# A change to a kernel

A Trainium2 kernel in raw Bass. Each change is traced through the code before it is run; then its result is given, and at the end why.

## The inputs

From the reference program:

~~~python
D_MODEL = 1024
BATCH = 1
SEQ = 512
DEPTH = 1
CHUNK = 64
N_LEFT_CHUNKS = 8
BAND = (N_LEFT_CHUNKS + 1) * CHUNK
HEAD_DIM = 64
N_HEADS_A = 8
N_HEADS_B = 8
WIDTH_A = N_HEADS_A * HEAD_DIM
WIDTH_B = N_HEADS_B * HEAD_DIM
POOL_WINDOWS = (2, 4, 8, 16)
N_POOL_GROUPS = len(POOL_WINDOWS)
POOL_GROUP_DIM = D_MODEL // 8
WIDTH_C = N_POOL_GROUPS * POOL_GROUP_DIM
N_BRANCHES = 3
MAX_REL_DIST = 2 * CHUNK
REL_TABLE = MAX_REL_DIST + CHUNK
D_FF = 2816
CONV_WIDTH = 3
Q_BLOCK = 128
EPS = 1e-6
IN_SIZES = (WIDTH_A, WIDTH_A, WIDTH_A, WIDTH_B, WIDTH_B, WIDTH_B, WIDTH_C,
            N_BRANCHES * D_MODEL)
IN_COLS = sum(IN_SIZES)
IN_SPLITS = [int(v) for v in np.cumsum(IN_SIZES)[:-1]]
kernel_name = "hybrid_chunk_causal_gated_branches"
_drawn_inputs = setup_inputs
def setup_inputs(seed: int = 0) -> dict:
    key = jax.random.key(seed)
    ks = jax.random.split(key, 20)
    f32 = jnp.float32
    n = lambda k, shape, s: jax.random.normal(k, shape, f32) * s
    L = DEPTH
    return {
        "x": n(ks[0], (BATCH, SEQ, D_MODEL), 1.0),
        "norm_mix": 1.0 + n(ks[1], (L, D_MODEL), 0.05),
        "w_in": n(ks[2], (L, D_MODEL, IN_COLS), D_MODEL ** -0.5),
        "b_gate": n(ks[3], (L, N_BRANCHES * D_MODEL), 0.1),
        "q_norm_a": 1.0 + n(ks[4], (L, HEAD_DIM), 0.05),
        "k_norm_a": 1.0 + n(ks[5], (L, HEAD_DIM), 0.05),
        "rel_bias_a": n(ks[6], (L, N_HEADS_A, REL_TABLE), 0.5),
        "w_pool": n(ks[7], (L, N_POOL_GROUPS, POOL_GROUP_DIM, POOL_GROUP_DIM), POOL_GROUP_DIM ** -0.5),
        "pool_scale": 1.0 + n(ks[8], (L, WIDTH_C), 0.1),
        "w_branch_a": n(ks[9], (L, WIDTH_A, D_MODEL), WIDTH_A ** -0.5),
        "w_branch_b": n(ks[10], (L, WIDTH_B, D_MODEL), WIDTH_B ** -0.5),
        "w_branch_c": n(ks[11], (L, WIDTH_C, D_MODEL), WIDTH_C ** -0.5),
        "w_out": n(ks[12], (L, D_MODEL, D_MODEL), D_MODEL ** -0.5),
        "norm_ffn": 1.0 + n(ks[13], (L, D_MODEL), 0.05),
        "w_up": n(ks[14], (L, D_MODEL, 2 * D_FF), D_MODEL ** -0.5),
        "conv_w": n(ks[15], (L, CONV_WIDTH, 2 * D_FF), CONV_WIDTH ** -0.5),
        "conv_b": n(ks[16], (L, 2 * D_FF), 0.02),
        "w_down": n(ks[17], (L, D_FF, D_MODEL), D_FF ** -0.5),
    }
def setup_inputs(seed=0):
    import zlib
    import numpy as np
    out = dict(_drawn_inputs(seed))
    spreads = {}
    factors = {'q_norm_a': 8.0, 'k_norm_a': 8.0, 'conv_b': 4.229}
    for name, (base, spread) in spreads.items():
        noise = np.random.default_rng([zlib.crc32(name.encode()), seed]).standard_normal(out[name].shape)
        drawn = base * np.exp(spread * noise) if base else spread * noise
        out[name] = __import__('jax').numpy.asarray(drawn.astype(out[name].dtype))
    for name, factor in factors.items():
        out[name] = (out[name] * factor).astype(out[name].dtype)
    return out
~~~

## The kernel

This version passes the check below. Parts that the changes do not touch are left out, as marked.

~~~python
import concourse.bass as bass
from concourse import mybir
from contextlib import ExitStack
FP32 = mybir.dt.float32
F32R = mybir.dt.float32r
ACT = mybir.ActivationFunctionType
ALU = mybir.AluOpType
P = 128
S = 512
TT = S // P
D = 1024
KD = D // P
HD = 64
PAIRS = 4
WB = 512
KB = WB // P
FF = 2816
KF = FF // P
EPS = 1e-6
REL = 192
REL_ROW = 640
MASKED = -1e30
WINDOWS = (2, 4, 8, 16)
GROUPS = (3, 2, 1, 0)
UNIT = KD * P
Q_A, K_A, V_A, Q_B, K_B, V_B, U_C, GATE = 0, 4, 8, 12, 16, 20, 24, 28
N_QK0 = 0
N_VA = 2
N_VB = 6
N_SLOT = 10
N_MERGE = N_SLOT + 4 * 8 + 2
N_OUT = N_MERGE + 3 * KD
N_UP = N_OUT + KD
N_DOWN = N_UP + 2 * KF
N_END = N_DOWN + KF
S_OFF = (896, 1024, 512, 0)
T_OFF = (0, 512, 1024, 896)
SCORES = 1280
PROJ = (0, 1)
HEAD = (5, 2)
V_A_BANKS = (2, 3, 4, 5)
V_B_BANKS = (6, 7, 0, 1)
PAR_BANK = 6
MIX = 4
def build(nc, x, norm_mix, w_in, b_gate, q_norm_a, k_norm_a, rel_bias_a, w_pool, pool_scale,
          w_branch_a, w_branch_b, w_branch_c, w_out, norm_ffn, w_up, conv_w, conv_b, w_down, out):
    ctx = ExitStack()
    with ctx:
        def sb(name, shape, dt=FP32):
            return ctx.enter_context(nc.sbuf_tensor(name, shape, dt))
        def sem(name):
            return ctx.enter_context(nc.semaphore(name))
        def region(kb, *specs):
            with ExitStack() as scope:
                if kb:
                    scope.enter_context(nc.sbuf_tensor(f"below_{specs[0][0]}", [P, 256 * kb], FP32))
                return [scope.enter_context(nc.sbuf_tensor(n, s, d)) for n, s, d in specs]
        w_raw = sb("w_raw", [P, 2, UNIT])
        w_hi = sb("w_hi", [P, 2, UNIT], F32R)
        w_lo = sb("w_lo", [P, 2, UNIT], F32R)
# ... lines 61 to 80 left out
        def pcol(where, i):
            t, c = where
            return par[:, t, c + i:c + i + 1] if isinstance(i, int) else par[:, t, bass.ds(i + c, 1)]
# ... lines 84 to 107 left out
        x_re, m_hi, m_lo, oc_hi, oc_lo = region(
            64, ("x_re", [P, TT, D], FP32), ("m_hi", [P, KD, S], F32R), ("m_lo", [P, KD, S], F32R),
            ("oc_hi", [P, KB, S], F32R), ("oc_lo", [P, KB, S], F32R))
        mg, = region(136, ("mg", [P, 4, S], FP32))
        x1, = region(0, ("x1", [P, TT, D], FP32))
# ... lines 113 to 117 left out
        a_hi, a_lo = region(124, ("a_hi", [P, 2, S], F32R), ("a_lo", [P, 2, S], F32R))
        out_sb, = region(92, ("out_sb", [P, 8, S], FP32))
        ps = ctx.enter_context(nc.psum_tensor("ps", [P, 8, S], FP32))
        frow_dram = nc.dram_tensor("rel_bias_rows", (8, REL_ROW), FP32, kind="Internal").ap()
# ... lines 122 to 162 left out
        x1_acc, x1_ready, x1_t_done, h2_hi, h2_lo = (sem("x1_acc"), sem("x1_ready"), sem("x1_t_done"), sem("h2_hi"),
                                                     sem("h2_lo"))
# ... lines 165 to 171 left out
        bank_done, out_ready, out_stored = sem("bank_done"), sem("out_ready"), sem("out_stored")
        block = ctx.enter_context(nc.Block())
        def r32(ap):
            return ap.bitcast(FP32)
        def own(h):
            return slice(HD * h, HD * h + HD)
        def segs():
            return [(qt, S_OFF[qt], P * (qt + 1)) for qt in (3, 2, 1, 0)]
        def seg2(qt):
            return S_OFF[qt] + (0, 1, 2, 3)[(3, 2, 0, 1).index(qt)]
# ... lines 182 to 189 left out
        out_v = out[0].rearrange("(t p) (h d) -> p t h d", p=P, h=2)
        @block.sync
        def _(sp):
            for t in range(TT):
                sp.dma_start(x_in[:, t, :], xw[:, t, :]).then_inc(x_landed[t], 16)
                if t == 0:
                    sp.dma_start(g_row[:, :], norm_mix[0].rearrange("(k c) -> k c", c=P)).then_inc(gmix_landed, 16)
            def load(n, slot, halves):
                if not (isinstance(n, int) and n < 2):
                    sp.wait_ge(lo_ready, n - 1)
                for i, src in enumerate(halves):
                    k, c = src.shape[1], src.shape[-1]
                    dst = w_raw[:, slot, i * k * c:(i + 1) * k * c].rearrange("p (k c) -> p k c", k=k)
                    sp.dma_start(dst, src).then_inc(w_landed[slot], 16)
            def cols(n, slot, view, j):
                load(n, slot, [view[:, 0:4, j, :], view[:, 4:8, j, :]])
            def values(n0, c0):
                for u in range(4):
                    load(n0 + u, u % 2, [win_c[:, 2 * u + i:2 * u + i + 1, c0:c0 + WB] for i in range(2)])
            cols(N_QK0, 0, win_v, Q_A)
            cols(N_QK0 + 1, 1, win_v, K_A)
            sp.wait_ge(rows_zero, 1)
            for src, (t, c), n in ((conv_w[0, 0], CW0, 44), (conv_w[0, 1], CW1, 44), (b_gate[0], BG, 24),
                                   (norm_ffn[0], GF, 8), (conv_w[0, 2], CW2, 44),
                                   (conv_b[0], CB, 44), (pool_scale[0], PSC, 4)):
                sp.dma_start(rows[c:c + n, t, :], src.rearrange("(r c) -> r c", c=P)).then_inc(rows_landed, 16)
            for src, (t, c) in ((q_norm_a, GQ), (k_norm_a, GK)):
                for i in range(2):
                    sp.dma_start(rows[c:c + 1, t, i * HD:(i + 1) * HD], src[:, :]).then_inc(rows_landed, 16)
            sp.dma_start(frow[:, 1, 0:REL], rel_bias_a[0]).then_inc(rel_landed, 16)
            values(N_VA, V_A * P)
            values(N_VB, V_B * P)
            def slot(s, qj, kj):
                b = N_SLOT + 4 * s
                cols(b, 0, win_v, qj)
                cols(b + 1, 1, win_v, kj)
                cols(b + 2, 0, win_v, GATE + 2 * s)
                cols(b + 3, 1, win_v, GATE + 2 * s + 1)
# ... lines 228 to 234 left out
            for i, g in enumerate(GROUPS):
                cols(b + i, i % 2, win_v, U_C + g)
            sp.wait_ge(negmax_ready, 8 * TT)
            sp.dma_start(wp_raw[:, :, :], w_pool[0].rearrange("g c e -> c g e")).then_inc(wp_landed, 16)
            for i in range(2):
                cols(b + 4 + i, i, win_v, GATE + 14 + i)
            with sp.Fori(0, KD // 2) as mm:
                for i in range(2):
# ... lines 243 to 246 left out
                    load(n + 2, i, [wc_v[:, 0:2, m, :], wc_v[:, 2:4, m, :]])
            sp.wait_ge(pl_ready, 4)
            sp.dma_start(x_re[:, :, :], xw).then_inc(xre_landed, 16)
            with sp.Fori(0, KD // 2) as kk:
                for i in range(2):
                    load(kk * 2 + (N_OUT + i), i, [wo_v[:, bass.ds(kk * 2 + i, 1), h, :] for h in range(2)])
            with sp.Fori(0, KF) as j:
                cols(j * 2 + N_UP, 0, wu_v, j)
                cols(j * 2 + (N_UP + 1), 1, wu_v, j + KF)
            with sp.Fori(0, KF // 2) as kk:
                for i in range(2):
                    load(kk * 2 + (N_DOWN + i), i, [wd_v[:, bass.ds(kk * 2 + i, 1), h, :] for h in range(2)])
            for b8 in range(8):
                sp.wait_ge(out_ready, b8 + 1)
                sp.dma_start(out_v[:, b8 // 2, b8 % 2, :], out_sb[:, b8, :]).then_inc(out_stored, 16)
            sp.wait_ge(out_stored, 8 * 16)
        @block.gpsimd
        def _(pool):
            pool.memset(rows[:, :, :], 0.0).then_inc(rows_zero, 1)
            pool.memset(ident[:, :], 0.0).then_inc(const_step, 1)
            pool.memset(r32(ones_all[:, :]), 1.0)
            pool.memset(eps[:, :], EPS)
            pool.memset(masked[:, 0, :], MASKED)
            pool.memset(masked[:, 1, :], 0.0)
            pool.memset(ident_b[:, :], 0.0)
# ... lines 272 to 280 left out
            pool.wait_ge(lo_ready, N_QK0 + 1)
            pool.tensor_tensor(w_lo[:, 1, :], w_raw[:, 1, :], r32(w_hi[:, 1, :]), ALU.subtract).then_inc(lo_ready, 1)
            pool.wait_ge(frow_ready, 3)
            pool.dma_start(frow_dram[:, :], frow[:, 0, :]).then_inc(frow_stored, 16)
            pool.wait_ge(frow_stored, 16)
            windows = bass.AP(frow_dram.tensor, 0, [[REL_ROW, 8], [1, P], [1, S]])
            def bias_load(hh, h):
                if not (isinstance(hh, int) and hh < 2):
                    pool.wait_ge(negmax_ready, hh * 4 - 4)
                pool.dma_start(bias_rev[:, h, :], windows[hh, :, :]).then_inc(bias_landed, 16)
                pool.wait_ge(bias_landed, hh * 16 + 16)
                pool.tensor_tensor(bias_rev[0:HD, h, 0:HD], masked[0:HD, 0, :], masked[0:HD, 1, :], ALU.add)\
                    .then_inc(bias_ready, 1)
            bias_load(0, 0)
            bias_load(1, 1)
            def newton_k(pair):
                pool.wait_ge(expq_done, pair * 2 + 2)
                pool.tensor_tensor(nt[:, 1, :], rn[:, 1, :], rn[:, 1, :], ALU.mult).then_inc(newton_step, 1)
                pool.wait_ge(newton_step, pair + 1)
                pool.tensor_tensor(nt[:, 1, :], nt[:, 1, :], sq[:, 1, :], ALU.mult).then_inc(rn_ready, 1)
            def o_split_lo(s, h):
                pool.wait_ge(o_hi_ready, s * 2 + h + 1)
                pool.tensor_tensor(o_lo[own(h), s, :], o_sum[own(h), h, :], r32(o_hi[own(h), s, :]), ALU.subtract)\
                    .then_inc(o_lo_ready, 1)
                pool.wait_ge(o_lo_ready, s * 2 + h + 1)
# ... lines 306 to 348 left out
        def _(act_e):
            a = act_e
            act = nc.scalar.activation
            def hi(n, slot):
                a.wait_ge(w_landed[slot], ((n // 2 + 1) * 32) if isinstance(n, int) else 0)
                if not (isinstance(n, int) and n < 2):
                    a.wait_ge(unit_done, n - 1)
                act(w_hi[:, slot, :], w_raw[:, slot, :], ACT.Copy).then_inc(hi_ready, 1)
            def hi_at(n, slot, half):
                a.wait_ge(w_landed[slot], half * 32 + 32)
                a.wait_ge(unit_done, n - 1)
                act(w_hi[:, slot, :], w_raw[:, slot, :], ACT.Copy).then_inc(hi_ready, 1)
# ... lines 361 to 375 left out
            def after(n):
                hi(n + 2, n % 2)
            def proj_a(t, i, bank, used, prev):
                a.wait_ge(unit_done, used)
                if prev:
                    a.wait_ge(qk_lo_ready, t - 1)
                act(qk_raw[:, i, :], ps[:, bank, :], ACT.Copy).then_inc(proj_raw, 1)
                act(sq[:, i, :], ps[:, bank, :], ACT.Square).then_inc(proj_sq, 1)
            def norms_a(t, bank):
                for i in range(2):
                    a.wait_ge(ss_done, t + (i + 1))
                    act(sq[:, i, :], ps[:, bank + i, :], ACT.Identity, scale=1.0 / HD, bias=eps[:, :])\
                        .then_inc(ms_done, 1)
                for i in range(2):
                    a.wait_ge(ms_done, t + (i + 1))
                    act(rn[:, i, :], sq[:, i, :], ACT.Ln).then_inc(lnq_done, 1)
                for i in range(2):
                    a.wait_ge(lnq_done, t + (i + 1))
                    act(rn[:, i, :], rn[:, i, :], ACT.Exp, scale=-0.5).then_inc(expq_done, 1)
            def hat_hi(t, i):
                a.wait_ge(hat_ready, t + 1)
                act(qk_hi[:, i, :], qk_raw[:, i, :], ACT.Copy).then_inc(qk_hi_ready, 1)
# ... lines 398 to 429 left out
            def v_split_hi(s, v, pair):
                if not (isinstance(s, int) and s == 0):
                    a.wait_ge(pv_done, s * 2)
                for h in range(2):
                    last = act(v_st[:, h, :, own(h)], v[:, :, bass.ds(pair * P + h * HD, HD)], ACT.Copy)
                last.then_inc(v_hi_ready, 1)
            def pt_split_hi(s, h, first):
                a.wait_ge(t_done, s * 2 + h + 1)
                if not first:
                    a.wait_ge(pv_done, s * 2 + h)
                flat = ps[:, HEAD[h]:HEAD[h] + 3, :].rearrange("p b c -> p (b c)")[:, 0:SCORES]
                act(pt_hi[:, :], flat, ACT.Copy).then_inc(pt_hi_ready, 1)
            def o_part(s, h):
                a.wait_ge(pv_done, s * 2 + h + 1)
                if not (isinstance(s, int) and s == 0):
                    a.wait_ge(o_lo_ready, s * 2 + (h - 1))
                act(o_sum[own(1 - h), h, :], ps[own(1 - h), HEAD[h], :], ACT.Copy).then_inc(o_part_ready, 1)
            def o_split_hi(s, h):
                a.wait_ge(o_sum_ready, s * 2 + h + 1)
                act(o_hi[own(h), s, :], o_sum[own(h), h, :], ACT.Copy).then_inc(o_hi_ready, 1)
            def gate_store(g, bank, used):
                a.wait_ge(unit_done, used)
                dst = gates[:, g, :]
                act(dst, ps[:, bank, :], ACT.Identity, bias=pcol(BG, g)).then_inc(gate_stored, 1)
# ... lines 454 to 523 left out
            attn_probs(s, 1, "B")
            def u_store(i, bank):
                a.wait_ge(unit_done, b + i + 1)
                if i == 0:
                    a.wait_ge(u_init, 1)
                act(u_pad[:, GROUPS[i], 16:16 + S], ps[:, bank, :], ACT.Copy).then_inc(u_stored, 1)
            u_store(0, PROJ[0])
            hi_at(b + 2, 0, half + 1)
# ... lines 532 to 539 left out
            def pl_hi_split(i):
                a.wait_ge(pl_ready, i + 1)
                if i >= 2:
                    a.wait_ge(mix_done, i - 1)
                act(pl_hi[:, i % 2, :], pl[:, :], ACT.Copy).then_inc(pl_hi_ready, 1)
            def oc_split_hi(i):
                a.wait_ge(mix_done, i + 1)
                g = GROUPS[i]
                act(oc_hi[:, g, :], ps[:, MIX + i, :], ACT.Copy, scale=pcol(PSC, g)).then_inc(oc_hi_ready, 1)
# ... lines 549 to 576 left out
                    hi_at(n + 2, i, h3 + ((N_MERGE + 3 * i + 2) // 2))
                    hi_at(n + 3, 1 - i, h3 + ((N_MERGE + 3 * i + 3) // 2))
                    a.wait_ge(unit_done, n + 2)
                    act(mg[:, 3, :], ps[:, 4 * i + 2, :], ACT.Sigmoid, bias=pcol(BG, m + 2 * KD)).then_inc(sig_c, 1)
                    hi_at(n + 4, i, h3 + ((N_MERGE + 3 * i + 4) // 2))
                    a.wait_ge(mg_ready, m + 1)
                    act(m_hi[:, m, :], mg[:, 0, :], ACT.Copy).then_inc(m_hi_ready, 1)
            a.preload_act_table_set("natural_log_exp_and_others")
            def x1_square(t):
                a.wait_ge(x1_ready, t + 1)
                act(sq_x1[:, :], x1[:, t, :], ACT.Square, accum_out=tok[:, 0, t:t + 1]).then_inc(x1_ssq, 1)
                a.wait_ge(x1_ssq, t + 1)
            for u in range(2, KD):
                hi(N_OUT + u, u % 2)
            hi(N_UP, 0)
            x1_square(0)
            x1_square(1)
            hi(N_UP + 1, 1)
            for k in range(KD):
# ... lines 596 to 603 left out
            hi(N_UP + 2, 0)
            a.wait_ge(r_in_psum, 1)
            act(r_ffn[:, :], ps[:, 4, :], ACT.Copy).then_inc(r_ready, 1)
            def up(jj, first):
                for i in range(2):
                    j = jj * 2 + i
                    n = jj * 4 + (N_UP + 2 * i)
                    for gv in range(2):
                        e = 2 * i + gv
                        if not (first and e == 0):
                            hi_at(n + gv + 2, gv, jj * 2 + (N_UP // 2 + i + 1))
                        a.wait_ge(cin_ready, jj * 4 + (e + 1))
                        if not first:
                            a.wait_ge(act_ready, jj * 2 + (i - 1))
                        act(conv_out[:, e, :], conv_in[:, e, 2:2 + S], ACT.Identity, scale=pcol(CW2, j + KF * gv),
                            bias=pcol(CB, j + KF * gv)).then_inc(tap_init, 1)
                    a.wait_ge(conv_done, jj * 4 + (2 * i + 1))
                    act(sg[:, i, :], conv_out[:, 2 * i, :], ACT.Sigmoid).then_inc(sg_ready, 1)
            def a_split(k, slot, first):
                a.wait_ge(act_ready, k + 1)
                if not first:
                    a.wait_ge(unit_done, k + (N_DOWN - 1))
                act(a_hi[:, slot, :], act_sb[:, k, :], ACT.Copy).then_inc(a_hi_ready, 1)
            up(0, True)
            with a.Fori(1, KF // 2 - 1) as jj:
                up(jj, False)
            a_split(0, 0, True)
            a_split(1, 1, True)
            up(KF // 2 - 1, False)
            with a.Fori(0, KF // 2 - 1) as kk:
                for i in range(2):
                    hi_at(kk * 2 + (N_DOWN + i + 2), i, kk + (N_DOWN // 2 + 1))
                    a_split(kk * 2 + (i + 2), i, False)
        @block.vector
        def _(d):
            v = nc.vector
            def lo(n, slot):
                d.wait_ge(hi_ready, n + 1)
                v.tensor_tensor(w_lo[:, slot, :], w_raw[:, slot, :], r32(w_hi[:, slot, :]), ALU.subtract)\
                    .then_inc(lo_ready, 1)
            v.memset(ones_heads[:, :], 0.0).then_inc(heads_step, 1)
            d.wait_ge(heads_step, 1)
            v.memset(ones_heads[0:HD, 0:HD], 1.0)
# ... lines 647 to 649 left out
            for t in range(TT):
                ms, r, c = tok[:, 1, t:t + 1], tok[:, 3, t:t + 1], tok[:, 4, t:t + 1]
                d.wait_ge(ssq_done, t + 1)
                v.tensor_scalar(ms, tok[:, 0, t:t + 1], 1.0 / D, EPS, ALU.mult, ALU.add).then_inc(tok_step, 1)
                d.wait_ge(exp0_done, t + 1)
                d.wait_ge(tok_step, 2 * t + 1)
                v.scalar_tensor_tensor(out=c, in0=r, scalar=ms, in1=r, op0=ALU.mult, op1=ALU.mult).then_inc(tok_step, 1)
                d.wait_ge(tok_step, 2 * t + 2)
                v.tensor_scalar(c, c, -0.5, 1.5, ALU.mult, ALU.add).then_inc(rstd_ready, 1)
                d.wait_ge(rstd_ready, t + 1)
                v.tensor_scalar(x_scaled[:, t, :], x_in[:, t, :], r, c, ALU.mult, ALU.mult).then_inc(xs_ready, 1)
# ... lines 661 to 666 left out
            d.wait_ge(rel_landed, 16)
            v.tensor_scalar(frow[:, 0, 64:64 + REL], frow[:, 1, 0:REL], 8.0, None, ALU.mult).then_inc(frow_ready, 1)
            d.wait_ge(frow_ready, 1)
            v.tensor_copy(frow[:, 0, 0:64], frow[:, 0, 64:65].to_broadcast([8, 64])).then_inc(frow_ready, 1)
            v.tensor_copy(frow[:, 0, 64 + REL:], frow[:, 0, 63 + REL:64 + REL].to_broadcast([8, REL_ROW - 64 - REL]))\
                .then_inc(frow_ready, 1)
            def newton_half_q(pair):
                d.wait_ge(expq_done, pair * 2 + 1)
                v.tensor_tensor(nt[:, 0, :], rn[:, 0, :], rn[:, 0, :], ALU.mult).then_inc(newton_q, 1)
                d.wait_ge(newton_q, pair * 2 + 1)
                v.tensor_tensor(nt[:, 0, :], nt[:, 0, :], sq[:, 0, :], ALU.mult).then_inc(newton_q, 1)
            def hat(pair, i):
                t = pair * 2 + i
                if i == 0:
                    d.wait_ge(newton_q, t + 2)
                else:
                    d.wait_ge(rn_ready, pair + 1)
                d.wait_ge(proj_raw, t + 1)
                v.scalar_tensor_tensor(out=nt[:, i, :], in0=nt[:, i, :], scalar=-3.0, in1=rn[:, i, :],
                                       op0=ALU.add, op1=ALU.mult).then_inc(refined, 1)
                d.wait_ge(refined, t + 1)
                v.scalar_tensor_tensor(out=qk_raw[:, i, :], in0=qk_raw[:, i, :], scalar=qk_gain[:, i:i + 1],
                                       in1=nt[:, i, :], op0=ALU.mult, op1=ALU.mult).then_inc(hat_ready, 1)
            def hat_lo(t, i):
                d.wait_ge(qk_hi_ready, t + 1)
                v.tensor_tensor(qk_lo[:, i, :], qk_raw[:, i, :], r32(qk_hi[:, i, :]), ALU.subtract)\
                    .then_inc(qk_lo_ready, 1)
# ... lines 694 to 697 left out
            d.wait_ge(par_ready, 1)
            v.tensor_scalar(qk_gain[:, :], par[:, GQ[0], GQ[1]:GQ[1] + 2], -0.5, None, ALU.mult).then_inc(gain_ready, 1)
            d.wait_ge(gain_ready, 1)
            lo(N_VA + 1, 1)
# ... lines 702 to 713 left out
            def scores_of(h, c, n):
                return ps[:, HEAD[h]:HEAD[h] + 3, :].rearrange("p b c -> p (b c)")[:, c:c + n]
            def softmax_logits(s, h):
                for qt, c, n in segs():
                    v.tensor_tensor_reduce(out=pa[h][:, c:c + n], in0=scores_of(h, c, n), in1=bias_rev[:, h, n - 1::-1],
                                           scale=-0.125, scalar=-MASKED, op0=ALU.add, op1=ALU.min,
                                           accum_out=hstat[:, h, 0, qt:qt + 1]).then_inc(negmax_ready, 1)
            def softmax_scale(s, h):
                hh = s * 2 + h
                for i, (qt, c, n) in enumerate(segs()):
                    d.wait_ge(exp_done, hh * 4 + (i + 1))
                    v.reciprocal(hstat[:, h, 2, qt:qt + 1], hstat[:, h, 1, qt:qt + 1]).then_inc(recip_done, 1)
                    d.wait_ge(recip_done, hh * 4 + (i + 1))
                    last = v.tensor_scalar(pa[h][:, c:c + n], pa[h][:, c:c + n], hstat[:, h, 2, qt:qt + 1], None, ALU.mult)
                last.then_inc(p_ready, 1)
            def stick_scan(s, h):
                hh = s * 2 + h
                d.wait_ge(keep_done, hh - 7)
                d.wait_ge(p_ready, hh)
                for qt, c, n in segs():
                    e = seg2(qt)
                    last = v.tensor_tensor_scan(rev(suffix, e, n), rev(keep[h], c, n), rev(keep[h], c, n), 1.0,
                                                ALU.mult, ALU.bypass)
                last.then_inc(scan_done, 1)
            def stick_weights(s, h):
                hh = s * 2 + h
                d.wait_ge(scan_done, hh - 7)
                d.wait_ge(beta_done, hh - 7)
                for qt, c, n in segs():
                    e = seg2(qt)
                    last = v.tensor_tensor(pa[h][:, c:c + n], pa[h][:, c:c + n], suffix[:, e + 1:e + 1 + n], ALU.mult)
                last.then_inc(p_ready, 1)
            def rev(buf, c, n):
                return buf[:, c:c + n][:, ::-1]
            def v_split_lo(s, vv, pair):
                d.wait_ge(v_hi_ready, s + 1)
                for h in range(2):
                    last = v.tensor_tensor(v_st[:, h, :, own(1 - h)], vv[:, :, bass.ds(pair * P + h * HD, HD)],
                                           r32(v_st[:, h, :, own(h)]), ALU.subtract)
                last.then_inc(v_lo_ready, 1)
            def pt_split_lo(s, h):
                d.wait_ge(pt_hi_ready, s * 2 + h + 1)
                v.tensor_tensor(pt_lo[:, :], scores_of(h, 0, SCORES), r32(pt_hi[:, :]), ALU.subtract).then_inc(pt_lo_ready, 1)
            def o_sum_up(s, h):
                d.wait_ge(o_part_ready, s * 2 + h + 1)
                v.tensor_tensor(o_sum[own(h), h, :], ps[own(h), HEAD[h], :], o_sum[own(1 - h), h, :], ALU.add)\
                    .then_inc(o_sum_ready, 1)
            def raw_lo(t, i):
                d.wait_ge(qk_hi_ready, t + 1)
                v.tensor_tensor(qk_lo[:, i, :], ps[:, PROJ[i], :], r32(qk_hi[:, i, :]), ALU.subtract)\
                    .then_inc(qk_lo_ready, 1)
# ... lines 765 to 841 left out
            d.wait_ge(inv_step, 1)
            v.tensor_tensor_scan(inv[:, 1, :], inv[:, 0, :], inv[:, 0, :], 0.0, ALU.add, ALU.bypass).then_inc(inv_step, 1)
            d.wait_ge(inv_step, 2)
            v.reciprocal(inv[:, 2, :], inv[:, 1, :]).then_inc(inv_step, 1)
# ... lines 846 to 862 left out
            def pooled_lo(i):
                d.wait_ge(pl_hi_ready, i + 1)
                v.tensor_tensor(pl_lo[:, i % 2, :], pl[:, :], r32(pl_hi[:, i % 2, :]), ALU.subtract)\
                    .then_inc(pl_lo_ready, 1)
            def oc_split_lo(i):
                g = GROUPS[i]
                d.wait_ge(oc_hi_ready, i + 1)
                v.scalar_tensor_tensor(out=oc_lo[:, g, :], in0=ps[:, MIX + i, :], scalar=pcol(PSC, g),
                                       in1=r32(oc_hi[:, g, :]), op0=ALU.mult, op1=ALU.subtract).then_inc(oc_lo_ready, 1)
# ... lines 872 to 887 left out
            oc_split_lo(3)
            def merge(mm, i, first):
                m = mm * 2 + i
                n = mm * 6 + (N_MERGE + 3 * i)
# ... lines 892 to 898 left out
                v.tensor_tensor(mg[:, 0, :], ps[:, bank, :], gm[0], ALU.mult)
                v.tensor_tensor(mg[:, 1, :], ps[:, bank + 1, :], gm[1], ALU.mult).then_inc(mg_step, 1)
                d.wait_ge(mg_step, m * 3 + 1)
                v.tensor_tensor(mg[:, 0, :], mg[:, 0, :], mg[:, 1, :], ALU.add).then_inc(mg_step, 1)
                lo(n + 3, 1 - i)
                d.wait_ge(sig_c, m + 1)
                d.wait_ge(unit_done, n + 3)
                v.tensor_tensor(mg[:, 2, :], ps[:, bank + 3, :], mg[:, 3, :], ALU.mult).then_inc(mg_step, 1)
                d.wait_ge(mg_step, m * 3 + 3)
                v.tensor_tensor(mg[:, 0, :], mg[:, 0, :], mg[:, 2, :], ALU.add).then_inc(mg_ready, 1)
                lo(n + 4, i)
                d.wait_ge(m_hi_ready, m + 1)
                at = m
                v.tensor_tensor(m_lo[:, at, :], mg[:, 0, :], r32(m_hi[:, at, :]), ALU.subtract).then_inc(m_lo_ready, 1)
            merge(0, 0, True)
            merge(0, 1, False)
            with d.Fori(1, KD // 2) as mm:
                merge(mm, 0, False)
                merge(mm, 1, False)
            for u in range(2, KD):
                lo(N_OUT + u, u % 2)
            lo(N_UP, 0)
            d.wait_ge(xre_landed, 16)
            for t in range(TT):
                if t < TT - 1:
                    d.wait_ge(x1_acc, t + 1)
                else:
                    d.wait_ge(unit_done, N_OUT + KD)
                v.tensor_tensor(x1[:, t, :].rearrange("p (h c) -> p h c", h=2), ps[:, 2 * t:2 * t + 2, :],
                                x_re[:, t, :].rearrange("p (h c) -> p h c", h=2), ALU.add).then_inc(x1_ready, 1)
            lo(N_UP + 1, 1)
            for k in range(KD):
                d.wait_ge(h2_hi, k + 1)
                v.scalar_tensor_tensor(out=h_lo[:, k, :], in0=ps[:, k, :], scalar=pcol(GF, k), in1=r32(h_hi[:, k, :]),
                                       op0=ALU.mult, op1=ALU.subtract).then_inc(h2_lo, 1)
            ms, r, c, r1 = (tok[:, i, :] for i in (1, 3, 4, 5))
            d.wait_ge(x1_ssq, TT)
            v.tensor_scalar(ms, tok[:, 0, :], -0.5 / D, -0.5 * EPS, ALU.mult, ALU.add).then_inc(ffn_step, 1)
            d.wait_ge(x1_exp, 1)
            d.wait_ge(ffn_step, 1)
# ... lines 939 to 941 left out
            d.wait_ge(ffn_step, 3)
            v.scalar_tensor_tensor(out=r1, in0=c, scalar=1.5, in1=r, op0=ALU.add, op1=ALU.mult).then_inc(ffn_step, 1)
            d.wait_ge(ffn_step, 4)
            for t in range(TT):
# ... lines 946 to 955 left out
            d.wait_ge(cin_zero, 1)
            def taps(jj, i, gv):
                j, e = jj * 2 + i, 2 * i + gv
                count = jj * 4 + (e + 1)
                d.wait_ge(tap_init, count)
                v.scalar_tensor_tensor(out=conv_out[:, e, :], in0=conv_in[:, e, 1:1 + S], scalar=pcol(CW1, j + KF * gv),
                                       in1=conv_out[:, e, :], op0=ALU.mult, op1=ALU.add).then_inc(tap1_done, 1)
                d.wait_ge(tap1_done, count)
                v.scalar_tensor_tensor(out=conv_out[:, e, :], in0=conv_in[:, e, 0:S], scalar=pcol(CW0, j + KF * gv),
                                       in1=conv_out[:, e, :], op0=ALU.mult, op1=ALU.add).then_inc(conv_done, 1)
            def conv_input(jj, i, gv):
                n, e = jj * 4 + (N_UP + 2 * i), 2 * i + gv
                d.wait_ge(unit_done, n + gv + 1)
                v.tensor_tensor(conv_in[:, e, 2:2 + S], ps[:, e, :], r_ffn[:, :], ALU.mult).then_inc(cin_ready, 1)
            def up(jj):
                for i in range(2):
                    n = jj * 4 + (N_UP + 2 * i)
                    for gv in range(2):
                        conv_input(jj, i, gv)
                        lo(n + gv + 2, gv)
                        taps(jj, i, gv)
            def up_first():
                conv_input(0, 0, 0)
                lo(N_UP + 3, 1)
                conv_input(0, 0, 1)
                taps(0, 0, 0)
                taps(0, 0, 1)
                for gv in range(2):
                    conv_input(0, 1, gv)
                    lo(N_UP + 4 + gv, gv)
                    taps(0, 1, gv)
            def a_split(k, slot):
                d.wait_ge(a_hi_ready, k + 1)
                src = act_sb[:, k, :]
                v.tensor_tensor(a_lo[:, slot, :], src, r32(a_hi[:, slot, :]), ALU.subtract).then_inc(a_lo_ready, 1)
            up_first()
            with d.Fori(1, KF // 2 - 1) as jj:
                up(jj)
            a_split(0, 0)
            a_split(1, 1)
            up(KF // 2 - 1)
            with d.Fori(0, KF // 2 - 1) as kk:
                for i in range(2):
                    lo(kk * 2 + (N_DOWN + i + 2), i)
                    a_split(kk * 2 + (i + 2), i)
            for b8 in range(8):
                d.wait_ge(bank_done, b8 + 1)
                h = b8 % 2
                v.tensor_tensor(out_sb[:, b8, :], ps[:, b8, :], x1[:, b8 // 2, h * S:h * S + S], ALU.add)\
                    .then_inc(out_ready, 1)
        @block.tensor
        def _(pe):
            mm3 = nc.tensor.matmul
            def product(dst, l_hi, l_lo, r_hi, r_lo, start, stop, **kw):
                mm3(dst, l_hi, r_lo, start=start, stop=False, **kw)
                mm3(dst, l_hi, r_hi, start=False, stop=False, **kw)
                return mm3(dst, l_lo, r_hi, start=False, stop=stop, **kw)
            def tile_of(n, slot, bank, channels_ready=None, midway=None):
                pe.wait_ge(lo_ready, n + 1)
                for k in range(KD):
                    c = slice(k * P, k * P + P)
                    if channels_ready is not None:
                        pe.wait_ge(channels_ready, k + 1)
                    if midway is not None and k == KD // 2:
                        midway()
                    last = product(ps[:, bank, :], w_hi[:, slot, c], w_lo[:, slot, c], h_hi[:, k, :], h_lo[:, k, :],
                                   k == 0, k == KD - 1)
                last.then_inc(unit_done, 1)
            pe.wait_ge(const_ready, 1)
            pe.wait_ge(gmix_landed, 16)
            nc.tensor.transpose(ps[:, 0, 0:KD], g_row[:, :], ident[0:KD, 0:KD]).then_inc(gmix_in_psum, 1)
            pe.wait_ge(gmix_ready, 1)
            for t in range(TT):
# ... lines 1029 to 1039 left out
            def values(n0, banks, u):
                pe.wait_ge(lo_ready, n0 + u + 1)
                for kk in range(2):
                    k = 2 * u + kk
                    for t in range(TT):
                        c = slice(kk * WB, kk * WB + WB)
                        tk = slice(t * P, t * P + P)
                        last = product(ps[:, banks[t], :], h_hi[:, k, tk], h_lo[:, k, tk], w_hi[:, u % 2, c],
                                       w_lo[:, u % 2, c], k == 0, k == KD - 1)
                        if n0 == N_VB and k == KD - 1 and t == 1:
                            last.then_inc(v_b_half, 1)
                last.then_inc(unit_done, 1)
            def sumsq(t, i, bank):
                pe.wait_ge(proj_sq, t + 1)
                mm3(ps[:, bank, :], ones_heads[:, :], sq[:, i, :], start=True, stop=True).then_inc(ss_done, 1)
            values(N_VA, V_A_BANKS, 0)
            pe.wait_ge(par_ready, 1)
# ... lines 1057 to 1080 left out
            def transposes(s, h):
                pe.wait_ge(p_ready, s * 2 + h + 1)
                flat = ps[:, HEAD[h]:HEAD[h] + 3, :].rearrange("p b c -> p (b c)")
                for kt in range(TT):
                    for qt in range(kt, TT):
                        c = T_OFF[kt] + P * (qt - kt)
                        last = nc.tensor.transpose(flat[:, c:c + P],
                                                   pa[h][:, S_OFF[qt] + kt * P:S_OFF[qt] + kt * P + P], ident[:, :])
                last.then_inc(t_done, 1)
            def output(s, h):
                if h == 0:
                    pe.wait_ge(v_lo_ready, s + 1)
                pe.wait_ge(pt_lo_ready, s * 2 + h + 1)
                for kt in range(TT):
                    n = S - P * kt
                    c = slice(T_OFF[kt], T_OFF[kt] + n)
                    mm3(ps[:, HEAD[h], P * kt:S], v_st[:, h, kt, :], pt_lo[:, c], start=kt == 0, stop=False)
                    last = mm3(ps[:, HEAD[h], P * kt:S], v_st[:, h, kt, :], pt_hi[:, c], start=False, stop=kt == TT - 1)
                last.then_inc(pv_done, 1)
            def slot_begin(s, attn):
                pe.wait_ge(qk_lo_ready, s * 2 + 2)
                if isinstance(s, int) and s == 0:
                    pe.wait_ge(v_stored, 1)
                    pe.wait_ge(v_b_stored, 1)
                else:
                    pe.wait_ge(o_sum_ready, s * 2)
                scores(s, attn)
                if isinstance(s, int) and s == 0:
                    pe.wait_ge(v_stored, 2)
                else:
                    pe.wait_ge(gate_stored, s * 2 - 1)
# ... lines 1112 to 1142 left out
                def out_0_transposes_1():
                    output(s, 0)
                    transposes(s, 1)
# ... lines 1146 to 1159 left out
            def mix(i):
                g = GROUPS[i]
                pe.wait_ge(pl_lo_ready, i + 1)
                product(ps[:, MIX + i, :], wp_hi[:, g, :], wp_lo[:, g, :], pl_hi[:, i % 2, :], pl_lo[:, i % 2, :],
                        True, True).then_inc(mix_done, 1)
            pe.wait_ge(u_stored, 3)
            tile_of(b + 4, 0, PROJ[0])
# ... lines 1167 to 1173 left out
            mix(3)
            def merge(mm, i, first):
                m = mm * 2 + i
                n = mm * 6 + (N_MERGE + 3 * i)
# ... lines 1178 to 1207 left out
            def out_unit(k, slot, first=False, last=False):
                pe.wait_ge(lo_ready, k + (N_OUT + 1))
                pe.wait_ge(m_lo_ready, k + 1)
                for b8 in range(8):
                    t, h = b8 // 2, b8 % 2
                    if first and b8 == 4:
                        pe.wait_ge(mg_ready, KD)
                    tk, c = slice(t * P, t * P + P), slice(h * S, h * S + S)
                    done = product(ps[:, b8, :], m_hi[:, k, tk], m_lo[:, k, tk], w_hi[:, slot, c], w_lo[:, slot, c],
                                   first, last)
                    if last and h == 1 and t < TT - 1:
                        done.then_inc(x1_acc, 1)
                done.then_inc(unit_done, 1)
            pe.wait_ge(mg_ready, KD - 1)
            for k in range(KD):
                out_unit(k, k % 2, first=k == 0, last=k == KD - 1)
            def x1_transposes(t, k0, k1):
                for k in range(k0, k1):
                    last = nc.tensor.transpose(ps[:, k, t * P:t * P + P], x1[:, t, k * P:k * P + P], ident[:, :])
                return last
            pe.wait_ge(x1_ready, 2)
            x1_transposes(0, 0, 4)
            x1_transposes(1, 0, 4)
            pe.wait_ge(x1_ready, 3)
            x1_transposes(0, 4, 6)
            x1_transposes(1, 4, 6)
            x1_transposes(2, 0, 6)
            pe.wait_ge(x1_ready, 4)
            for k in range(6):
                x1_transposes(3, k, k + 1).then_inc(x1_t_done, 1)
            for k in range(6, KD):
                for t in range(TT):
                    last = x1_transposes(t, k, k + 1)
                last.then_inc(x1_t_done, 1)
            def spread_r():
                pe.wait_ge(diag_ready, 1)
                mm3(ps[:, 4, :], ones_all[:, :], r_lo[:, :, :], start=True, stop=False)
                mm3(ps[:, 4, :], ones_all[:, :], r_hi[:, :, :], start=False, stop=True).then_inc(r_in_psum, 1)
            def up(jj, first):
                for i in range(2):
                    for gv in range(2):
                        e = 2 * i + gv
                        if not first:
                            pe.wait_ge(cin_ready, jj * 4 + (e - 3))
                        tile_of(jj * 4 + (N_UP + e), gv, e, channels_ready=h2_lo if first and e == 0 else None)
                        if first and e == 1:
                            spread_r()
            up(0, True)
            with pe.Fori(1, KF // 2) as jj:
                up(jj, False)
            def down(k, slot, start):
                pe.wait_ge(lo_ready, k + (N_DOWN + 1))
                pe.wait_ge(a_lo_ready, k + 1)
                for b8 in ((4, 5, 6, 7, 0, 1, 2, 3) if start else range(8)):
                    t, h = b8 // 2, b8 % 2
                    if start and b8 == 0:
                        pe.wait_ge(cin_ready, 2 * KF)
                    tk, c = slice(t * P, t * P + P), slice(h * S, h * S + S)
                    last = product(ps[:, b8, :], a_hi[:, slot, tk], a_lo[:, slot, tk], w_hi[:, slot, c],
                                   w_lo[:, slot, c], start, False)
                last.then_inc(unit_done, 1)
            down(0, 0, True)
            down(1, 1, False)
            with pe.Fori(1, KF // 2 - 1) as kk:
                down(kk * 2, 0, False)
                down(kk * 2 + 1, 1, False)
            down(KF - 2, 0, False)
            pe.wait_ge(lo_ready, N_END)
            pe.wait_ge(a_lo_ready, KF)
            for b8 in range(8):
                t, h = b8 // 2, b8 % 2
                tk, c = slice(t * P, t * P + P), slice(h * S, h * S + S)
                product(ps[:, b8, :], a_hi[:, 1, tk], a_lo[:, 1, tk], w_hi[:, 1, c], w_lo[:, 1, c], False, True)\
                    .then_inc(bank_done, 1)
_INS = ["x", "norm_mix", "w_in", "b_gate", "q_norm_a", "k_norm_a", "rel_bias_a", "w_pool", "pool_scale",
        "w_branch_a", "w_branch_b", "w_branch_c", "w_out", "norm_ffn", "w_up", "conv_w", "conv_b", "w_down"]
def kernel(**inputs):
    import numpy as _np
    import concourse.bacc as _bacc
    from concourse import mybir as _mybir
    from concourse.bass_utils import run_bass_kernel_spmd as _run
    nc = _bacc.Bacc("TRN2", target_bir_lowering=False, num_devices=1)
    arrays, args = {}, []
    for name in _INS:
        a = _np.ascontiguousarray(inputs[name])
        arrays[f"in_{name}_dram"] = a
        args.append(nc.dram_tensor(f"in_{name}_dram", a.shape, _mybir.dt.from_np(a.dtype), kind="ExternalInput").ap())
    args.append(nc.dram_tensor("out_0_dram", (1, S, D), _mybir.dt.float32, kind="ExternalOutput").ap())
    build(nc, *args)
    r = _run(nc, [arrays], core_ids=[0])
    return r.results[0]["out_0_dram"]
~~~

## The check

Each version is built for the chip and then run in the instruction-level simulator with its race detector on. The run must end, and the outputs must be finite and agree with the reference within bounds. A version can fail by a data race, a semaphore race, a deadlock, NaN or inf, wrong values, a read of memory that it has not written, or a refusal by the build. The simulator fills memory that was never written with NaN and refuses most reads of bytes that still belong to an earlier tile.

## Change 1, to the kernel above

~~~diff
--- before.py
+++ after.py
@@ -256,10 +256,14 @@
             with sp.Fori(0, KF // 2) as kk:
                 for i in range(2):
                     load(kk * 2 + (N_DOWN + i), i, [wd_v[:, bass.ds(kk * 2 + i, 1), h, :] for h in range(2)])
-            for b8 in range(8):
+            for b8 in range(7):
                 sp.wait_ge(out_ready, b8 + 1)
                 sp.dma_start(out_v[:, b8 // 2, b8 % 2, :], out_sb[:, b8, :]).then_inc(out_stored, 16)
-            sp.wait_ge(out_stored, 8 * 16)
+            for q in range(2):
+                o = slice(q * (S // 2), (q + 1) * (S // 2))
+                sp.wait_ge(out_ready, 8 + q)
+                sp.dma_start(out_v[:, TT - 1, 1, o], out_sb[:, 7, o]).then_inc(out_stored, 16)
+            sp.wait_ge(out_stored, 9 * 16)
         @block.gpsimd
         def _(pool):
             pool.memset(rows[:, :, :], 0.0).then_inc(rows_zero, 1)
@@ -583,7 +587,7 @@
                     act(m_hi[:, m, :], mg[:, 0, :], ACT.Copy).then_inc(m_hi_ready, 1)
             a.preload_act_table_set("natural_log_exp_and_others")
             def x1_square(t):
-                a.wait_ge(x1_ready, t + 1)
+                a.wait_ge(x1_ready, t + 1 if t < TT - 1 else TT + 1)
                 act(sq_x1[:, :], x1[:, t, :], ACT.Square, accum_out=tok[:, 0, t:t + 1]).then_inc(x1_ssq, 1)
                 a.wait_ge(x1_ssq, t + 1)
             for u in range(2, KD):
@@ -610,13 +614,15 @@
                     n = jj * 4 + (N_UP + 2 * i)
                     for gv in range(2):
                         e = 2 * i + gv
-                        if not (first and e == 0):
+                        if not (first and e in (0, 2)):
                             hi_at(n + gv + 2, gv, jj * 2 + (N_UP // 2 + i + 1))
                         a.wait_ge(cin_ready, jj * 4 + (e + 1))
                         if not first:
                             a.wait_ge(act_ready, jj * 2 + (i - 1))
                         act(conv_out[:, e, :], conv_in[:, e, 2:2 + S], ACT.Identity, scale=pcol(CW2, j + KF * gv),
                             bias=pcol(CB, j + KF * gv)).then_inc(tap_init, 1)
+                    if first and i == 0:
+                        hi(N_UP + 4, 0)
                     a.wait_ge(conv_done, jj * 4 + (2 * i + 1))
                     act(sg[:, i, :], conv_out[:, 2 * i, :], ACT.Sigmoid).then_inc(sg_ready, 1)
             def a_split(k, slot, first):
@@ -919,13 +925,17 @@
                 lo(N_OUT + u, u % 2)
             lo(N_UP, 0)
             d.wait_ge(xre_landed, 16)
-            for t in range(TT):
-                if t < TT - 1:
-                    d.wait_ge(x1_acc, t + 1)
+            for t in range(TT - 1):
+                d.wait_ge(x1_acc, t + 1)
+                v.tensor_tensor(x1[:, t, :].rearrange("p (h c) -> p h c", h=2), ps[:, 2 * t:2 * t + 2, :],
+                                x_re[:, t, :].rearrange("p (h c) -> p h c", h=2), ALU.add).then_inc(x1_ready, 1)
+            for h in range(2):
+                c = slice(h * S, h * S + S)
+                if h == 0:
+                    d.wait_ge(x1_acc, TT)
                 else:
                     d.wait_ge(unit_done, N_OUT + KD)
-                v.tensor_tensor(x1[:, t, :].rearrange("p (h c) -> p h c", h=2), ps[:, 2 * t:2 * t + 2, :],
-                                x_re[:, t, :].rearrange("p (h c) -> p h c", h=2), ALU.add).then_inc(x1_ready, 1)
+                v.tensor_tensor(x1[:, TT - 1, c], ps[:, 6 + h, :], x_re[:, TT - 1, c], ALU.add).then_inc(x1_ready, 1)
             lo(N_UP + 1, 1)
             for k in range(KD):
                 d.wait_ge(h2_hi, k + 1)
@@ -979,11 +989,13 @@
                 lo(N_UP + 3, 1)
                 conv_input(0, 0, 1)
                 taps(0, 0, 0)
+                lo(N_UP + 4, 0)
                 taps(0, 0, 1)
-                for gv in range(2):
-                    conv_input(0, 1, gv)
-                    lo(N_UP + 4 + gv, gv)
-                    taps(0, 1, gv)
+                conv_input(0, 1, 0)
+                taps(0, 1, 0)
+                conv_input(0, 1, 1)
+                lo(N_UP + 5, 1)
+                taps(0, 1, 1)
             def a_split(k, slot):
                 d.wait_ge(a_hi_ready, k + 1)
                 src = act_sb[:, k, :]
@@ -998,10 +1010,15 @@
                 for i in range(2):
                     lo(kk * 2 + (N_DOWN + i + 2), i)
                     a_split(kk * 2 + (i + 2), i)
-            for b8 in range(8):
+            for b8 in range(7):
                 d.wait_ge(bank_done, b8 + 1)
                 h = b8 % 2
                 v.tensor_tensor(out_sb[:, b8, :], ps[:, b8, :], x1[:, b8 // 2, h * S:h * S + S], ALU.add)\
+                    .then_inc(out_ready, 1)
+            for q in range(2):
+                o = slice(q * (S // 2), (q + 1) * (S // 2))
+                d.wait_ge(bank_done, 8 + q)
+                v.tensor_tensor(out_sb[:, 7, o], ps[:, 7, o], x1[:, TT - 1, S + q * (S // 2):S + (q + 1) * (S // 2)], ALU.add)\
                     .then_inc(out_ready, 1)
         @block.tensor
         def _(pe):
@@ -1010,13 +1027,13 @@
                 mm3(dst, l_hi, r_lo, start=start, stop=False, **kw)
                 mm3(dst, l_hi, r_hi, start=False, stop=False, **kw)
                 return mm3(dst, l_lo, r_hi, start=False, stop=stop, **kw)
-            def tile_of(n, slot, bank, channels_ready=None, midway=None):
+            def tile_of(n, slot, bank, channels_ready=None, midway=None, midway_at=KD // 2):
                 pe.wait_ge(lo_ready, n + 1)
                 for k in range(KD):
                     c = slice(k * P, k * P + P)
                     if channels_ready is not None:
                         pe.wait_ge(channels_ready, k + 1)
-                    if midway is not None and k == KD // 2:
+                    if midway is not None and k == midway_at:
                         midway()
                     last = product(ps[:, bank, :], w_hi[:, slot, c], w_lo[:, slot, c], h_hi[:, k, :], h_lo[:, k, :],
                                    k == 0, k == KD - 1)
@@ -1215,7 +1232,7 @@
                     tk, c = slice(t * P, t * P + P), slice(h * S, h * S + S)
                     done = product(ps[:, b8, :], m_hi[:, k, tk], m_lo[:, k, tk], w_hi[:, slot, c], w_lo[:, slot, c],
                                    first, last)
-                    if last and h == 1 and t < TT - 1:
+                    if last and (h == 1 or t == TT - 1) and b8 < 7:
                         done.then_inc(x1_acc, 1)
                 done.then_inc(unit_done, 1)
             pe.wait_ge(mg_ready, KD - 1)
@@ -1229,13 +1246,12 @@
             x1_transposes(0, 0, 4)
             x1_transposes(1, 0, 4)
             pe.wait_ge(x1_ready, 3)
-            x1_transposes(0, 4, 6)
-            x1_transposes(1, 4, 6)
-            x1_transposes(2, 0, 6)
+            x1_transposes(2, 0, 4)
             pe.wait_ge(x1_ready, 4)
-            for k in range(6):
+            for k in range(4):
                 x1_transposes(3, k, k + 1).then_inc(x1_t_done, 1)
-            for k in range(6, KD):
+            pe.wait_ge(x1_ready, 5)
+            for k in range(4, KD):
                 for t in range(TT):
                     last = x1_transposes(t, k, k + 1)
                 last.then_inc(x1_t_done, 1)
@@ -1249,9 +1265,8 @@
                         e = 2 * i + gv
                         if not first:
                             pe.wait_ge(cin_ready, jj * 4 + (e - 3))
-                        tile_of(jj * 4 + (N_UP + e), gv, e, channels_ready=h2_lo if first and e == 0 else None)
-                        if first and e == 1:
-                            spread_r()
+                        tile_of(jj * 4 + (N_UP + e), gv, e, channels_ready=h2_lo if first and e == 0 else None,
+                                midway=spread_r if first and e == 1 else None, midway_at=KD - 2)
             up(0, True)
             with pe.Fori(1, KF // 2) as jj:
                 up(jj, False)
@@ -1277,8 +1292,13 @@
             for b8 in range(8):
                 t, h = b8 // 2, b8 % 2
                 tk, c = slice(t * P, t * P + P), slice(h * S, h * S + S)
-                product(ps[:, b8, :], a_hi[:, 1, tk], a_lo[:, 1, tk], w_hi[:, 1, c], w_lo[:, 1, c], False, True)\
-                    .then_inc(bank_done, 1)
+                if b8 < 7:
+                    product(ps[:, b8, :], a_hi[:, 1, tk], a_lo[:, 1, tk], w_hi[:, 1, c], w_lo[:, 1, c], False, True)\
+                        .then_inc(bank_done, 1)
+            for q in range(2):
+                c, o = slice(S + q * (S // 2), S + (q + 1) * (S // 2)), slice(q * (S // 2), (q + 1) * (S // 2))
+                product(ps[:, 7, o], a_hi[:, 1, tk], a_lo[:, 1, tk], w_hi[:, 1, c], w_lo[:, 1, c], False, q == 1,
+                        skip_group_check=True).then_inc(bank_done, 1)
 _INS = ["x", "norm_mix", "w_in", "b_gate", "q_norm_a", "k_norm_a", "rel_bias_a", "w_pool", "pool_scale",
         "w_branch_a", "w_branch_b", "w_branch_c", "w_out", "norm_ffn", "w_up", "conv_w", "conv_b", "w_down"]
 def kernel(**inputs):
~~~

### Trace

**1. Diff, hunk by hunk.**
- sync tail: seven whole-bank stores, then two halves of `out_sb[:, 7, :]`; final wait 9*16.
- scalar `x1_square`: the last token tile waits `x1_ready` 5.
- scalar `up`, first trip: the split of unit N_UP+4 moves ahead of the first `conv_done` wait.
- vector x1: tile 3 becomes two adds, banks 6 and 7; `x1_ready` reaches 5.
- vector `up_first`: `lo(N_UP + 4, 0)` moves ahead of `taps(0, 0, 1)`.
- vector tail: bank 7 is read in two halves of 256 columns; `bank_done` and `out_ready` reach 9.
- tensor `tile_of`: `midway_at` added, default still KD // 2.
- tensor `out_unit`: `x1_acc` also on bank 6.
- tensor transposes: regrouped as channels 0-3 and 4-7.
- tensor `up`: `spread_r` runs inside unit N_UP+1 at k = 6.
- tensor tail: bank 7's last product becomes two products, `skip_group_check=True`.

**2. Does `x1_acc` count to what the vector engine waits for?** At k = 7 the condition `(h == 1 or t == TT - 1) and b8 < 7` holds for b8 = 1, 3, 5, 6. Values 1, 2, 3 release tiles 0, 1, 2. Value 4 releases `ps[:, 6, :]`. Bank 7 waits `unit_done` 68+8 = 76. While bank 6 is read, the tensor engine writes only bank 7. Matmuls complete in program order, so the count covers the earlier banks. This closes on `d.wait_ge(x1_acc, TT)`.

**3. Are the transposes fed and are their banks free?** `x1_ready` 2 means banks 0-3 are evacuated; tiles 0 and 1 go into banks 0-3. At 3, tile 2 goes to the same banks. At 4, `x1[:, 3, 0:512]` exists, which is exactly k = 0..3 for tile 3. The vector engine may then be reading bank 7, while the writes go to banks 0-3. At 5, k = 4..7 write banks 4-7, and all x1 is complete. `x1_t_done` gets 4 + 4 = 8 increments in channel order. The `Square` of tile 3 reads both halves and waits `TT + 1` = 5; tile 2 still waits 3. Closed by `pe.wait_ge(x1_ready, 5)`.

**4. Can the early write of half of tile 3 hit a live buffer?** `x1` starts at region offset 0 and covers 16 KiB. `x_re` starts at 64 KiB and `m_hi` at 80 KiB, so the operands of unit 75 are elsewhere. The split lengthens no buffer.

**5. Can `spread_r` in the middle of unit 77 deadlock or spoil a bank?** It writes bank 4, while the open group is in bank 1, so the two zero regions differ. Bank 4 was read for channel 4 by both splits; unit 76 waited `h2_lo` up to 8, so those reads are over. Unit 77 now completes only after `diag_ready`. The printed `hi(N_UP + 2, 0)` waits `unit_done` 77, which is unit 76 finished, not unit 77. The scalar engine then waits `r_in_psum`, and gets it. The code that raises `diag_ready` is partly left out (lines 939 to 941 and 946 to 955); nothing printed makes it depend on `unit_done` 78.

**6. Is the moved N_UP+4 split ordered and free of a cycle?** N_UP = 76, so n = 80. `hi(80, 0)` waits `w_landed[0]` at (40+1)*32 = 1312; the former `hi_at` used half 40, also 1312. It waits `unit_done` 79, so unit 78, the previous user of slot 0, is complete.
- Vector: cin 1, lo(79), cin 2, taps 0, lo(80), taps 1.
- Scalar: tap 1, hi(79), tap 2, hi(80), then `conv_done` 1.

lo(80) waits `hi_ready` 81. hi(80) needs cin 2, already given, and unit 78, whose `lo_ready` 79 is already given. The tensor engine has no `cin_ready` wait on this first trip. The scalar wait on `conv_done` 1 is met by taps 0. No cycle follows.

**7. Second half of the first trip.** cin 3 needs `unit_done` 79. Scalar tap 3 follows, then `taps(0, 1, 0)`. cin 4 needs `unit_done` 80. hi(81) waits `unit_done` 80 and comes after tap 3, so `lo(N_UP + 5, 1)` with `hi_ready` 82 is served. Split increments remain in order 79, 80, 81, and `conv_done` remains 1, 2, 3, 4. The following middle trips use the unchanged `up(jj)`. This closes.

**8. Do the counts and slices of the tail agree?** `bank_done` takes values 1..7 for banks 0..6, then 8 and 9. The vector engine waits 1..7, 8, 9; sync waits the same values of `out_ready`. Stores total 7 + 2 = 9, hence 144. The `tk` used after the loop is from b8 = 7, so t = 3, correct. Weight columns are 512:768 and 768:1024; PSUM columns are 0:256 and 256:512; residual columns match. Both products use start False, continuing sums from earlier units. Values are correct if accesses do not collide.

**9. Who holds bank 7 between `bank_done` 8 and 9?** The q = 0 product ends with `.then_inc(bank_done, 1)`, giving 8. The tensor engine goes directly to q = 1: three matmuls into `ps[:, 7, 256:512]`, with no wait between. The vector engine is released by `d.wait_ge(bank_done, 8 + q)` at 8 and reads `ps[:, 7, 0:256]` on all 128 partitions. Could another wait hold either? The tensor engine's waits `lo_ready` N_END and `a_lo_ready` KF are before the loop; the vector engine waits for nothing else. So the read and the q = 1 writes are unordered.

**10. Do disjoint columns make it safe?** One bank is 2 KiB, 512 fp32, so both halves are bank 7. The Trainium skill's PSUM page says that a TensorE write and a VectorE read on one bank and quadrant at once raise `PSUM_COLLISION`, even at disjoint columns, and that colliding readers mostly get wrong data; it calls for guarding by bank and quadrant, not by address. All four quadrants are shared here. Before the change the bank 7 read waited for the last matmul into that bank. `skip_group_check=True` concerns the accumulation group and adds no ordering.

**11. Is it the only such place?** In the x1 split the halves are separate banks, 6 and 7, so it is clean. `spread_r` is on bank 4 while the open unit is on bank 1. For banks 0..6 of the tail, each read follows the last write into its bank.

**12. Weighing.** The semaphore counts, the moved splits and the x1 regrouping hold on the printed lines. The fault is the half-bank read of `ps[:, 7, 0:256]` beside the writes to `ps[:, 7, 256:512]`, met at the end on any schedule where the vector engine has caught up. The forecast is a data race in the form of a PSUM bank conflict. The remaining doubt is whether the detector judges by bank or by bytes; judged by bytes, the version would pass.

Verdict before the run: it fails with a data race (chance of passing: 27 in 100).

### Result

The version failed with a data race.

~~~text
PsumBankConflict: PSUM bank conflict (core 0): DVE READ(ps) and the earlier PE WRITE(ps) both use PSUM bank 7, partitions 0-31, and nothing orders them: the earlier instruction is PE instruction #3916 and engine DVE is only synchronized with PE instructions through #3913.
Prior Instruction I-5060 :  PE Matmult out=[dt.float32@ps_set+3840:[[4096, 128], [1, 256]]] in=[dt.float32r@w_hi_set+1792:[[2048, 128], [1, 256]], dt.float32r@a_lo_set+896:[[1024, 128], [1, 128]]] start_tensor_calc=False stop_tensor_calc=True tile_size=(128, 128) tile_position=(0, 0)  update:S[bank_done]++1
Current Instruction I-2796 : DVE TensorTensor wait:S[bank_done]>=8 out=[dt.float32@out_sb_set+3584:[[4096, 128], [1, 256]]] in=[dt.float32@ps_set+3584:[[4096, 128], [1, 256]], dt.float32@x1_set+3584:[[4096, 128], [1, 256]]] op=AluOpType.add  update:S[out_ready]++1
~~~

## Trying a fix

Steps 9 and 10 found it: PE #3916, at `ps_set+3840` (bank 7, column 256), is the q = 1 product's last matmul; DVE's `bank_done>=8` read at `+3584` is ordered only through #3913. Both reads need count 9.

~~~diff
--- before.py
+++ after.py
@@ -1018,5 +1018,5 @@
             for q in range(2):
                 o = slice(q * (S // 2), (q + 1) * (S // 2))
-                d.wait_ge(bank_done, 8 + q)
+                d.wait_ge(bank_done, 9)
                 v.tensor_tensor(out_sb[:, 7, o], ps[:, 7, o], x1[:, TT - 1, S + q * (S // 2):S + (q + 1) * (S // 2)], ALU.add)\
                     .then_inc(out_ready, 1)
~~~

`bank_done` 9 comes from the last matmul into bank 7, so both half reads follow every write there. The tensor engine waits for nothing in the tail, so no cycle arises; `out_ready` still reaches 8 and 9, and the split products and stores stay. The remaining risks are the group opened over 512 columns and stopped over 256, and the left-out lines around `diag_ready` and the regrouped transposes. They weigh little. Chance of passing: 92 in 100.

The patched version stopped with an error in the simulator.

~~~text
RuntimeError: Attempt to read from psum tensor ps but that data is in the middle of an accumulation group. 
~~~

### A second try, on top of the first

The bank conflict is no longer reported; the first try's patch fell short, since a second fault shows. The message names `ps` but neither bank nor instruction, so the place is likely, not stated. Every `down` product passes stop False over all 512 columns of bank 7. In the tail, q = 0 passes `q == 1`, thus False, on columns 0:256; only q = 1 stops, on 256:512. Columns 0:256 never get a stop, and the vector engine reads them. `skip_group_check=True` does not close them. Banks 0 to 6 stop at full width. A repair can stop all 512 columns. Because both reads must follow the last write, the halved product releases nothing early; one full product gives count 8 and closes the group, while both half adds and stores remain.

~~~diff
--- before.py
+++ after.py
@@ -1018,5 +1018,5 @@
             for q in range(2):
                 o = slice(q * (S // 2), (q + 1) * (S // 2))
-                d.wait_ge(bank_done, 9)
+                d.wait_ge(bank_done, 8)
                 v.tensor_tensor(out_sb[:, 7, o], ps[:, 7, o], x1[:, TT - 1, S + q * (S // 2):S + (q + 1) * (S // 2)], ALU.add)\
                     .then_inc(out_ready, 1)
@@ -1293,11 +1293,6 @@
                 t, h = b8 // 2, b8 % 2
                 tk, c = slice(t * P, t * P + P), slice(h * S, h * S + S)
-                if b8 < 7:
-                    product(ps[:, b8, :], a_hi[:, 1, tk], a_lo[:, 1, tk], w_hi[:, 1, c], w_lo[:, 1, c], False, True)\
-                        .then_inc(bank_done, 1)
-            for q in range(2):
-                c, o = slice(S + q * (S // 2), S + (q + 1) * (S // 2)), slice(q * (S // 2), (q + 1) * (S // 2))
-                product(ps[:, 7, o], a_hi[:, 1, tk], a_lo[:, 1, tk], w_hi[:, 1, c], w_lo[:, 1, c], False, q == 1,
-                        skip_group_check=True).then_inc(bank_done, 1)
+                product(ps[:, b8, :], a_hi[:, 1, tk], a_lo[:, 1, tk], w_hi[:, 1, c], w_lo[:, 1, c], False, True)\
+                    .then_inc(bank_done, 1)
 _INS = ["x", "norm_mix", "w_in", "b_gate", "q_norm_a", "k_norm_a", "rel_bias_a", "w_pool", "pool_scale",
         "w_branch_a", "w_branch_b", "w_branch_c", "w_out", "norm_ffn", "w_up", "conv_w", "conv_b", "w_down"]
~~~

Bank 7 now ends as banks 0 to 6 do, with a stop over all 512 columns. `bank_done` ends at 8, and both half adds wait for it, so no read meets a write or an open group. `out_ready` still reaches 9 and `out_stored` 144. A small risk remains that the message, which names no bank, came from another read, or that a later fault is still hidden. Chance of passing: 95 in 100.

The patched version passed the check.

The run confirms that the two edits together pass; it was not run on a chip. The patch cures the bank conflict: each read of bank 7 follows its last write. It gives up the halved product on the tensor engine, while the half adds and half stores stay. The tries' "Both reads need count 9" and "Because both reads must follow the last write" are too strict. A wait of the tensor engine for the first half's read, placed ahead of the q = 1 matmuls, would order the two as well. Neither that nor stopping both halves separately was tried.

## Why change 1 failed

Two engines must be ordered by PSUM bank and quadrant, not by address. The skill's PSUM page states this, and the first message applies it. Before the change, one product wrote all of bank 7, and its `bank_done` 8 came after the last write, so the read was safe.

The runs showed a second fault behind the first. In the simulator, data of an accumulation group may be read once a product with stop True has closed the group. For this group the failing version passed stop True only in the q = 1 product, on columns 256:512 and with `skip_group_check=True`, and 0:256 was still open, whatever the count waited for. The message names no bank, but putting back the full product, which stops all 512 columns and has no `skip_group_check=True`, removed it. On a chip this part would likely be harmless: the same page reports that `last_mm` has no observable effect and that a synchronised read of a partial sum is allowed.

For the conflict a chip would be exposed too (not run): the page reports `PSUM_COLLISION` for a TensorE write against a VectorE read at disjoint columns when they overlap in time, with mostly wrong data for the reader.

The trace in hindsight. Step 9 decided the first fault, with step 10 supplying the rule. The 1312, 76 and 144 also hold.

One sentence of step 2 is false, though harmless. While bank 6 is read, the tensor engine may write more than bank 7: `x1_ready` already stands at 3, so once bank 7 is finished the transposes of tiles 0 to 2 can write banks 0-3. None of these is bank 6, so the step's conclusion stands.

The doubt left in step 12, whether the detector judges by bank or by bytes, is settled: it names bank 7 for disjoint columns. The same step's "judged by bytes, the version would pass" does not stand, since the open group would have stopped the run. Step 8 is right about the columns and sums, but it looked at start False and left out the stop `q == 1`, which the first try kept.

Steps 5 and 6 leaned on left-out lines, for `diag_ready` and for the split of unit 78. The patched version keeps those edits and passed, so they caused no failure in the simulator.

To carry over. When a final product is split by columns so that evacuation can start sooner, check whether the halves share a PSUM bank and quadrant. If they do, the read of one half and the matmuls into the other must be ordered, even though the columns are disjoint: either the read waits for the last of these matmuls, or they wait for the read. For the simulator, check also that a product with stop True has closed the accumulation group before any of its columns is read.
